# A change to a kernel

A Trainium2 kernel in raw Bass. Each change is traced through the code before it is run; then its result is given, and at the end why.

## The inputs

From the reference program:

~~~python
D_MODEL = 1024
BATCH = 1
SEQ = 256
DEPTH = 1
RET_HEADS = 8
RET_HEAD_DIM = 128
RET_WIDTH = RET_HEADS * RET_HEAD_DIM
RET_CHUNK = 128
ROPE_BASE = 10000.0
GN_EPS = 1e-5
POOL_WINDOWS = (2, 4, 8, 16)
POOL_GROUPS = len(POOL_WINDOWS)
POOL_WIDTH = D_MODEL
POOL_GROUP = POOL_WIDTH // POOL_GROUPS
N_BRANCHES = 2
IN_WIDTH = 4 * RET_WIDTH + POOL_WIDTH + N_BRANCHES * D_MODEL
N_EXPERTS = 32
TOP_K = 4
D_FF = D_MODEL
SWIGLU_ALPHA = 1.702
SWIGLU_LIMIT = 7.0
EXPERT_BLOCK = 128
PLE_DIM = 256
RMS_EPS = 1e-6
kernel_name = "hybrid_retention_pool_moe_block"
_drawn_inputs = setup_inputs
def setup_inputs(seed: int = 0) -> dict:
    key = jax.random.key(seed)
    ks = jax.random.split(key, 24)
    f32 = jnp.float32
    nrm = lambda k, shape, scale: jax.random.normal(k, shape, f32) * scale
    L = DEPTH
    return {
        "x": nrm(ks[0], (BATCH, SEQ, D_MODEL), 1.0),
        "p": nrm(ks[1], (DEPTH, BATCH, SEQ, PLE_DIM), 1.0),
        "positions": jnp.broadcast_to(jnp.arange(SEQ, dtype=jnp.int32)[None], (BATCH, SEQ)),
        "g_mix_norm": 1.0 + nrm(ks[2], (L, D_MODEL), 0.05),
        "w_in": nrm(ks[3], (L, D_MODEL, IN_WIDTH), D_MODEL ** -0.5),
        "g_ret_norm": 1.0 + nrm(ks[4], (L, RET_WIDTH), 0.05),
        "w_pool": nrm(ks[5], (L, POOL_GROUPS, POOL_GROUP, POOL_GROUP), POOL_GROUP ** -0.5),
        "pool_scale": 1.0 + nrm(ks[6], (L, POOL_WIDTH), 0.05),
        "w_branch": nrm(ks[7], (L, N_BRANCHES, RET_WIDTH, D_MODEL), RET_WIDTH ** -0.5),
        "w_out": nrm(ks[8], (L, D_MODEL, D_MODEL), D_MODEL ** -0.5),
        "g_ffn_norm": 1.0 + nrm(ks[9], (L, D_MODEL), 0.05),
        "w_router": nrm(ks[10], (L, D_MODEL, N_EXPERTS), D_MODEL ** -0.5),
        "b_router": nrm(ks[11], (L, N_EXPERTS), 0.01),
        "w_gate_up": nrm(ks[12], (L, N_EXPERTS, D_MODEL, 2 * D_FF), D_MODEL ** -0.5),
        "b_gate_up": nrm(ks[13], (L, N_EXPERTS, 2 * D_FF), 0.01),
        "w_down": nrm(ks[14], (L, N_EXPERTS, D_FF, D_MODEL), D_FF ** -0.5),
        "b_down": nrm(ks[15], (L, N_EXPERTS, D_MODEL), 0.01),
        "g_ple_norm": 1.0 + nrm(ks[16], (L, D_MODEL), 0.05),
        "w_ple_gate": nrm(ks[17], (L, D_MODEL, D_MODEL), D_MODEL ** -0.5),
        "w_ple_proj": nrm(ks[18], (L, PLE_DIM, D_MODEL), PLE_DIM ** -0.5),
        "g_final": 1.0 + nrm(ks[19], (D_MODEL,), 0.05),
    }
def setup_inputs(seed=0):
    import zlib
    import numpy as np
    out = dict(_drawn_inputs(seed))
    spreads = {}
    factors = {'b_gate_up': 8.0, 'b_down': 8.0, 'g_ple_norm': 7.371}
    for name, (base, spread) in spreads.items():
        noise = np.random.default_rng([zlib.crc32(name.encode()), seed]).standard_normal(out[name].shape)
        drawn = base * np.exp(spread * noise) if base else spread * noise
        out[name] = __import__('jax').numpy.asarray(drawn.astype(out[name].dtype))
    for name, factor in factors.items():
        out[name] = (out[name] * factor).astype(out[name].dtype)
    return out
~~~

## The kernel

This version passes the check below. Parts that the changes do not touch are left out, as marked.

~~~python
from contextlib import ExitStack
import concourse.bass as bass
from concourse import mybir
F32 = mybir.dt.float32
F32R = mybir.dt.float32r
I32 = mybir.dt.int32
ALU = mybir.AluOpType
ACT = mybir.ActivationFunctionType
AX = mybir.AxisListType
P = 128
SEQ, D = 256, 1024
TILES = SEQ // P
KD = D // P
HEADS = 8
N_EXPERTS, TOP_K = 32, 4
WINDOWS = (2, 4, 8, 16)
BLOCK = 64
# ... lines 18 to 24 left out
SLOTS, SLOT = 20, 2048
N = 512
COLUMN_BLOCKS = [0, 1, 2, 3, 4, 5, 8, 9, 6, 7, 10, 11, 12, 13]
POOL_AFTER = 12
MIXER_SLOTS = 6
# ... lines 30 to 32 left out
MIXER_CHUNKS = 2 * MIXER_BLOCKS + 1
PARTS = 4
PIECE = 2 * N
# ... lines 36 to 42 stand in the diff
FINE = 2 * KD
MIXER_BUFFERS = (8, 7, 2, 4, 6, 3, 5, "hT")
FINE_UNITS = (12, 13, 14, 15, 0, 1, 2, 3, 8, 9, 10, 11, 4, 5, 6, 7)
LATE_PLACES = (8, 3, 9)
OUTSIDE = (6, 7)
BIGS = (PAIRS - 1) * PER_TURN + DOWNS
ALL_USED = FINE + BIGS
ROUTE_TURN, BIAS_TURN, EMBED_TURN, DRAIN_TURN = 7, 8, 9, 12
PLE_BLOCK = MIXER_BLOCKS
# ... lines 52 to 79 stand in the diff
    return c + (c >= POOL_CHUNK)
def ahead(block):
    return min(PARTS * (block + 1) + PIECES, PARTS * MIXER_BLOCKS)
IDENT, INVF = 0, P
# ... lines 84 to 87 left out
EYE = IOTA + BLOCKS_MAX * BLOCK + BLOCK
DMAT = EYE + N_EXPERTS
ZETA = DMAT + HEADS * P
# ... lines 91 to 98 stand in the diff
    def __init__(self, sem, tag):
        self.onehot_ready = sem(tag + "_onehot_ready")
        self.gathered = sem(tag + "_gathered")
# ... lines 102 to 106 left out
        self.act_ready = sem(tag + "_act_ready")
# ... lines 108 to 116 left out
class Count:
    def __init__(self):
        self.n, self.base = 0, 0
    def value(self):
        return self.base + self.n
def build(nc, t):
    ctx = ExitStack()
    with ctx:
        def sem(name):
            return ctx.enter_context(nc.semaphore(name))
        def sb(name, shape, over=None, before=0):
            views = []
            if over:
                with ExitStack() as freed:
                    if before:
                        freed.enter_context(nc.sbuf_tensor(name + "_before", [P, before], F32))
                    for n, part in over:
                        views.append(freed.enter_context(nc.sbuf_tensor(n, part, F32R)))
            return [ctx.enter_context(nc.sbuf_tensor(name, shape, F32))] + views
# ... lines 136 to 138 left out
        ring, over_0, over_1, _, w_split, _, _, over_B2, over_B4, _, over_B3, over_B5, over_hT = sb("ring", [P, SLOTS, SLOT], over_ring)
        x, = sb("x", [P, TILES, D])
        xn, over_xn = sb("xn", [P, TILES, D], (("over_xn", transposed),))
        B = {i: sb(f"B{i}", [P, 2048])[0] for i in (0, 1)}
        for unit, which in enumerate(MIXER_BUFFERS, MIXER_SLOTS + PIECES):
# ... lines 144 to 146 left out
        vecs, = sb("vecs", [P, VEC_COLUMNS])
        small, = sb("small", [P, 64])
        late, = sb("late", [P, 2 * D])
# ... lines 150 to 156 left out
        ps = ctx.enter_context(nc.psum_tensor("ps", [P, 8, N], F32))
        ident = const[:, IDENT:IDENT + P]
        tri = const[:, TRI:TRI + P]
        ones = const[:, ONES:ONES + P]
        def rows(buf, width=D):
# ... lines 162 to 185 left out
        hg = B[0][:, 0:D].rearrange("p (k s) -> p k s", k=KD)
        gate, up, slot_rows = B[0][:, D:2 * D], B[1][:, 0:D], B[1][:, 0:D]
# ... lines 188 to 192 left out
        at = [0]
# ... lines 194 to 205 left out
        counts = piece(N_EXPERTS)[0:1, :].bitcast(I32)
# ... lines 207 to 209 left out
        w_router = piece(KD * N_EXPERTS).rearrange("p (k e) -> p k e", k=KD)
        b_router = piece(N_EXPERTS)
# ... lines 212 to 220 left out
        b_down = late[0:N_EXPERTS, 0:D]
        g_final = late[:, D:2 * D]
# ... lines 223 to 226 left out
        pos, ss, rstd, neg, tot = (small[:, 2 * i:2 * i + 2] for i in range(5))
# ... lines 228 to 244 left out
        ss_ready, xn_ready, xT_psum, hT_ready = map(sem, ("ss_ready", "xn_ready", "xT_psum", "hT_ready"))
# ... lines 246 to 261 left out
        first = ExpertSemaphores(sem, "first")
        more = ExpertSemaphores(sem, "more")
        more.pair_done, more.order = sem("more_pair_done"), sem("more_order")
        used = first.chunk_used
        loaded = [sem(f"loaded{i}") for i in range(PLACES)]
        fine_loaded = mixer_loaded + [sem(f"fine_loaded{i}") for i in range(MIXER_SLOTS, FINE)]
# ... lines 268 to 270 left out
        last_rows = sem("last_rows")
# ... lines 272 to 286 left out
        def is_fine(s, pair):
            return s is first and pair == 0
        def is_last_down(s, pair, down):
            return s is first and down and pair == PAIRS - 1
        def chunk_number(pair, q, down):
            turn = pair + 1 if down else pair
            if turn == PAIRS:
                return (PAIRS - 1) * PER_TURN + q
            return (turn - 1) * PER_TURN + (UPS if down else 0) + q
        def place_of(s, pair, q, down):
            if s is first:
                return RING.place[chunk_number(pair, q, down)]
            return ((UPS if down else 0) + q) % MORE_PLACES
        def fine_place(unit):
            if unit in OUTSIDE:
                return (late, B[1])[OUTSIDE.index(unit)][:, :]
            return ring[:, unit, :]
        def place(at):
            return ring[:, UNITS * at:UNITS * (at + 1), :].rearrange("p a n -> p (a n)")
# ... lines 306 to 316 stand in the diff
            return FINE + (chunk_number(pair, UPS, False) if pair else 0)
        def used_down(s, pair):
            if s is more:
                return PER_TURN * pair + PER_TURN
            return FINE + chunk_number(pair, DOWNS, True)
        def piece_of(p):
            at = PLE_RAW[p // 2 - 2 * PLE_BLOCK] if p >= PARTS * PLE_BLOCK else chunk_of(p) % MIXER_SLOTS
            return ring[:, at, (p % 2) * PIECE:(p % 2 + 1) * PIECE]
        def split_of(p):
            return w_split[:, p % PIECES, :, :]
        def piece_loaded(eng, p):
            if p >= PARTS * PLE_BLOCK:
                eng.wait_ge(xT_or_gate_loaded[p // 2 - 2 * PLE_BLOCK], 32)
            elif p == 0:
                for c in range(2):
                    eng.wait_ge(first_loaded[c], 16)
            else:
                c = chunk_of(p)
                eng.wait_ge(mixer_loaded[c % MIXER_SLOTS], 16 * (c // MIXER_SLOTS + 1))
        def turns_before(unit):
            return len(range(unit, MIXER_CHUNKS, MIXER_SLOTS)) if unit < MIXER_SLOTS else 0
        def fine_done(unit):
            return 16 * (turns_before(unit) + 1)
# ... lines 340 to 353 stand in the diff
            else:
                turn = ((UPS if down else 0) + q) // MORE_PLACES
                eng.wait_ge(fine_loaded[at], more_loads(at) * 16 * pair + fine_done(at) + 16 * (turn + 1))
        def more_loads(at):
            return len(range(at, PER_TURN, MORE_PLACES))
        def up_ready(eng, s, pair, h, c):
# ... lines 360 to 388 stand in the diff
        def _(sp):
            def load(c):
                if c >= MIXER_SLOTS:
                    former = c - MIXER_SLOTS
                    if former == POOL_CHUNK:
                        sp.wait_ge(pool_projected, 4)
                    else:
                        sp.wait_ge(lo_ready, 2 * (former - (former > POOL_CHUNK)) + 2)
                sp.dma_start(ring[:, c % MIXER_SLOTS, :], t["mixer"][c]).then_inc(mixer_loaded[c % MIXER_SLOTS], 16)
            def load_xT(part):
                sp.dma_start(xT[:, 2 * part:2 * part + 2, :], t["xT"][:, 2 * part:2 * part + 2, :]).then_inc(xT_or_gate_loaded[part], 16)
            for c in range(2):
                columns = slice(c * N, (c + 1) * N)
                sp.dma_start(ring[:, 0, columns], t["mixer"][0, :, columns]).then_inc(first_loaded[c], 16)
            load_xT(1)
            sp.dma_start(ring[:, 0, PIECE:], t["mixer"][0, :, PIECE:]).then_inc(mixer_loaded[0], 16)
# ... lines 405 to 407 left out
            for i in range(TILES):
                sp.dma_start(x[:, i, :], t["x"][0, i * P:(i + 1) * P, :]).then_inc(x_loaded[i], 16)
            for c in range(2, MIXER_CHUNKS):
                load(c)
# ... lines 412 to 434 stand in the diff
                sp.dma_start(p_in, t["p"][0, 0].rearrange("(i p) n -> p i n", p=P)).then_inc(p_loaded, 16)
            def load_early(unit):
                former = MIXER_CHUNKS - 1 - (MIXER_CHUNKS - 1 - unit) % MIXER_SLOTS
                sp.wait_ge(lo_ready, 2 * (former - 1) + 2)
                load_fine(unit)
            def wait_for_piece(unit):
                piece = PARTS * MIXER_BLOCKS - 1 - (PARTS * MIXER_BLOCKS - 1 - (unit - MIXER_SLOTS)) % PIECES
                sp.wait_ge(piece_used, piece + 1)
            sp.wait_ge(pool_psum, 4)
            load_fine(OUTSIDE[0])
            load_fine(12)
            load_early(5)
            sp.wait_ge(piece_used, PARTS * (BRANCH + 3))
# ... lines 448 to 450 left out
            sp.wait_ge(branch_read, 3)
# ... lines 452 to 454 left out
            sp.wait_ge(branch_read, 4)
            load_big(1, 0, False)
            sp.wait_ge(mT_psum, 4)
# ... lines 458 to 464 left out
            load_big(1, 1, False)
            sp.wait_ge(logitT_psum, 1)
            for q in range(len(LATE_PLACES) - 1, UPS):
# ... lines 468 to 520 stand in the diff
            for i in range(TILES):
                sp.wait_ge(scaled, i + 1)
                sp.wait_ge(out_ready, i + 1)
                sp.dma_start(t["y"][0, i * P:(i + 1) * P, :], result[:, i, :]).then_inc(stored, 16)
            sp.wait_ge(stored, 16 * TILES)
        @block.tensor
        def _(pe):
# ... lines 528 to 536 left out
            def transpose16(src, done, free=None):
                for j in range(KD // 2):
                    if free:
                        semaphore, value, per_bank = free
                        pe.wait_ge(semaphore, value + per_bank * j)
# ... lines 542 to 686 left out
            def merged_to_width(half):
                pe.wait_ge(branch_read, 2 * half + 2)
# ... lines 689 to 714 left out
            for turn in range(4):
                half, n = turn // 2, turn % 2
# ... lines 717 to 763 left out
            def gather(s, pair):
                pe.wait_ge(s.onehot_ready, pair + 1)
                for b in range(2):
                    for c in range(KD // 2):
                        for i in range(TILES):
                            k = 4 * b + c
                            last = mm(ps[:, 6 + b, c * P:(c + 1) * P],
                                      xn[:, i, k * P:(k + 1) * P],
                                      onehot[:, i, :], i == 0, i == TILES - 1)
                    last.then_inc(s.gathered, 1)
            def both(s, pair, weights, lhsT, c, width, bank, frees):
                for n in range(width // N):
# ... lines 776 to 802 stand in the diff
                    if c % 4 == 0:
                        pe.wait_ge(s.actT_ready, 2 * pair + 1 + c // 4)
                    for h in range(2):
                        down_ready(pe, s, pair, h, c)
                    both(s, pair, down_weights, lhsT, c, D, bank, c % DOWN_ROWS == DOWN_ROWS - 1)
            def scatter_weights(s, pair):
                pe.wait_ge(s.sw_ready, pair + 1)
                for i in range(TILES):
                    last = pe.transpose(ps[:, 3, i * P:(i + 1) * P], weighted[:, i, :], ident)
# ... lines 812 to 854 left out
            def pair_turn(turn, is_first=False):
# ... lines 856 to 878 left out
                lhsT = held_actT[turn - 1].rearrange("p (k s) -> p k s", k=KD) if drained else actT
                down(first, turn - 1, 4, lhsT)
# ... lines 881 to 897 stand in the diff
                up_bias(more, j)
                gate_up(more, j)
                pe.wait_ge(more.up_read, j + 1)
                scatter_weights(more, j)
                act_to_width(more, j, 6)
                down(more, j)
                scatter(more, j)
                pe.wait_ge(more.pair_done, j + 1)
            def skipped():
                for s, n in ((more.gathered, 2), (more.chunk_used, PER_TURN), (more.swt_done, 1),
                             (more.act_xposed, 2), (more.scattered, 4)):
                    pe.sem_inc(s, n)
# ... lines 910 to 931 left out
            scatter(first, PAIRS - 2)
            last_lhsT = last_actT.rearrange("p (k s) -> p k s", k=KD)
# ... lines 934 to 947 stand in the diff
            pe.wait_ge(first.acc_done, 4 * (PAIRS - 1))
            pe.wait_ge(first.st_ready, PAIRS)
# ... lines 950 to 967 left out
        def _(pool):
# ... lines 969 to 988 left out
            for i in range(TILES):
                pool.wait_ge(half_squares, TILES + i + 1)
                step(nc.gpsimd.tensor_tensor(ss[:, i:i + 1], ss[:, i:i + 1], ss_half[:, 1, i:i + 1], ALU.add))
                nc.gpsimd.tensor_tensor(rstd[:, i:i + 1], ss[:, i:i + 1], exponent[:, 0:1], ALU.pow).then_inc(rstd_ready, 1)
        @block.scalar
        def _(act_eng):
            e = act_eng
            e.dma_start(vecs[:, :], t["vectors"]).then_inc(vec_loaded, 16)
# ... lines 997 to 1009 left out
            def high(parts, psum, n, g, done, bank=4, blocks=range(KD)):
                for c in blocks:
                    if c % 2 == 0:
                        e.wait_ge(psum, n + c // 2 + 1)
                    nc.scalar.activation(parts[0][:, c, :], ps[:, bank + c // 2, (c % 2) * SEQ:(c % 2 + 1) * SEQ], ACT.Copy,
                                         scale=vecs[:, g + c:g + c + 1]).then_inc(done, 1)
            def high_x(c):
                nc.scalar.activation(hT_parts[0][:, c, :], xT[:, c, :], ACT.Copy,
                                     scale=vecs[:, G_MIX + c:G_MIX + c + 1]).then_inc(hT_hi, 1)
# ... lines 1019 to 1047 left out
            def read_block(j, dst, func):
# ... lines 1049 to 1051 left out
                for i in range(TILES):
                    nc.scalar.activation(dst[:, i, n * N:(n + 1) * N], ps[:, 2 * n + i, :], func,
                                         scale=rstd[:, i:i + 1]).then_inc(read_act, 1)
# ... lines 1055 to 1057 left out
            for j in range(4):
# ... lines 1059 to 1061 left out
                if j == 1:
                    for part in range(2):
                        e.dma_start(bias_raw[part * N_EXPERTS:(part + 1) * N_EXPERTS, :], t["b_gate_up"][0]).then_inc(bias_loaded, 16)
# ... lines 1065 to 1075 left out
            def silu_block(j):
# ... lines 1077 to 1079 left out
                for i in range(TILES):
                    nc.scalar.activation(silu_g[:, i, n * N:(n + 1) * N], ps[:, 2 * n + i, :], ACT.Sigmoid,
                                         scale=rstd[:, i:i + 1]).then_inc(sig_g, 1)
# ... lines 1083 to 1094 left out
            e.dma_start(w_router, t["w_router"][0].rearrange("(k p) n -> p k n", p=P)).then_inc(router_loaded, 16)
            e.dma_start(b_router, t["b_router"].to_broadcast([P, N_EXPERTS])).then_inc(router_loaded, 16)
# ... lines 1097 to 1105 left out
            for c in range(4):
                if c % 2 == 0:
                    e.wait_ge(xT_psum, c // 2 + 1)
                nc.scalar.activation(hT[:, c, :], ps[:, 4 + c // 2, (c % 2) * SEQ:(c % 2 + 1) * SEQ], ACT.Copy,
                                     scale=vecs[:, G_FFN + c:G_FFN + c + 1]).then_inc(hT_first, 1)
            for n in range(2):
                for i in range(TILES):
                    e.wait_ge(x_ready, TILES * n + i + 1)
                    if n:
                        e.wait_ge(ss_ready, TILES + i + 1)
                    nc.scalar.activation(gate[:, i * N:(i + 1) * N], x[:, i, n * N:(n + 1) * N], ACT.Square,
# ... lines 1117 to 1125 stand in the diff
                                     bias=neg[:, i:i + 1]).then_inc(exp_ready, 1)
            def sigmoid(s, pair):
                e.wait_ge(s.gate_ready, pair + 1)
                nc.scalar.activation(gate, gate, ACT.Sigmoid, scale=ALPHA).then_inc(s.sig_ready, 1)
            def read_actT(s, pair, bank=4):
                for half in range(2):
                    e.wait_ge(s.act_xposed, 2 * pair + half + 1)
                    nc.scalar.copy(B[1][:, D + half * N:D + (half + 1) * N], ps[:, bank + half, :]).then_inc(s.actT_ready, 1)
            def read_down(s, pair, bank=4):
                e.wait_ge(s.chunk_used, used_down(s, pair))
                nc.scalar.copy(slot_rows, two_banks(bank)).then_inc(s.os_ready, 1)
            def hold_actT(pair, bank):
                for half in range(2):
                    e.wait_ge(first.act_xposed, 2 * pair + half + 1)
                    nc.scalar.copy(held_actT[pair][:, half * N:(half + 1) * N], ps[:, bank + half, :]).then_inc(first.actT_ready, 1)
            def pair_turn(turn):
                if turn != DRAIN_TURN + 1:
                    read_actT(first, turn - 1)
                sigmoid(first, turn)
                e.wait_ge(first.act_ready, 2 * turn + 2)
# ... lines 1146 to 1152 stand in the diff
                read_down(more, j)
                e.wait_ge(more.pair_done, j + 1)
            def skipped():
                for s, n in ((more.sig_ready, 1), (more.actT_ready, 2), (more.os_ready, 1)):
                    e.sem_inc(s, n)
            sigmoid(first, 0)
            for turn in range(1, PAIRS):
# ... lines 1160 to 1163 left out
                if turn == 1:
                    e.wait_ge(used, FINE)
                    e.dma_start(b_down, t["b_down"][0]).then_inc(late_loaded, 16)
                    e.dma_start(g_final, t["g_final"].unsqueeze(0).to_broadcast([P, D])).then_inc(late_loaded, 16)
# ... lines 1168 to 1172 left out
            e.wait_ge(used, ALL_USED - DOWNS)
# ... lines 1174 to 1183 left out
            def gate_half(n, i):
# ... lines 1185 to 1188 left out
                nc.scalar.activation(ple_gate[:, n, i, :], ps[:, 4 + 2 * n + i, :], ACT.Sigmoid,
                                     scale=rstd[:, i:i + 1]).then_inc(gate_sig, 1)
# ... lines 1191 to 1196 left out
            def scale_first(i):
                e.wait_ge(scaled_gain, i + 1)
                e.wait_ge(rstd_ready, 5 + i)
                nc.scalar.activation(result[:, i, 0:N], result[:, i, 0:N], ACT.Copy, scale=rstd[:, i:i + 1]).then_inc(scaled, 1)
# ... lines 1201 to 1209 left out
        def _(dve):
            ve = nc.vector
            counts_of = {}
            order = [vec_order]
            def step(ins, s=None):
# ... lines 1215 to 1218 left out
                dve.wait_ge(s, c.value())
# ... lines 1220 to 1232 left out
            def low(parts, g, high, n, done, bank=4, blocks=range(KD)):
# ... lines 1234 to 1428 left out
            def make_weighted(s, experts, lows=(0, 0)):
                for h, (e, low) in enumerate(zip(experts, lows)):
                    for i in range(TILES):
                        last = h == 1 and i == TILES - 1
                        step(ve.tensor_scalar(weighted[:, i, h * BLOCK:(h + 1) * BLOCK],
                                              const[:, IOTA + low:IOTA + low + BLOCK],
                                              rank[:, i, bass.ds(e, 1)], comb[:, i, bass.ds(e, 1)],
                                              ALU.is_equal, ALU.mult), s.sw_ready if last else None)
# ... lines 1437 to 1443 stand in the diff
                if s is first and pair:
                    dve.wait_ge(s.act_xposed, 2 * pair)
                step(ve.tensor_scalar(gate, two_banks(0), LIMIT, None, ALU.min))
                step(ve.tensor_scalar(up, two_banks(2), LIMIT, -LIMIT, ALU.min, ALU.max), s.up_read)
            def add_and_gate(s=first):
                step(ve.scalar_tensor_tensor(up, up, 1.0, gate, ALU.add, ALU.mult), s.gate_ready)
            def finish_activation(s, pair):
                dve.wait_ge(s.sig_ready, pair + 1)
                for half in range(2):
# ... lines 1453 to 1505 left out
            pair_turn(1, is_first=True)
            def per_turn(s, order_sem):
                return {s.onehot_ready: 1, s.sw_ready: 1, s.gate_ready: 1, s.up_read: 1, s.acc_done: 4,
# ... lines 1509 to 1515 stand in the diff
                make_onehot(more, (e, e), (low, low + BLOCK))
                make_weighted(more, (e, e), (low, low + BLOCK))
                read_gather(more, j)
                clamp(more, j)
                activate(more, j)
                read_weights(more, j)
                accumulate(more, j)
                dve.sem_inc(more.pair_done, 1)
                for s, n in more_turn.items():
                    assert own(s).n == n, (s, own(s).n, n)
            def skipped():
                for s, n in more_turn.items():
                    dve.sem_inc(s, n)
                dve.sem_inc(more.pair_done, 1)
# ... lines 1530 to 1548 left out
            dve.wait_ge(used, ALL_USED)
# ... lines 1550 to 1555 left out
            dve.sem_inc(x_ready, 4)
# ... lines 1557 to 1577 left out
def constants():
# ... lines 1579 to 1586 left out
    scale = float(P) ** -0.5
# ... lines 1588 to 1596 left out
    for i, w in enumerate(WINDOWS):
        lag = pos[None, :] - pos[:, None]
        m = ((lag >= 0) & (lag < w)) / np.minimum(pos + 1, w)[None, :] - np.eye(SEQ)
        at = POOLM + 3 * P * i
        c[:, at:at + P], c[:, at + P:at + 2 * P], c[:, at + 2 * P:at + 3 * P] = m[:P, :P], m[:P, P:], m[P:, P:]
    return c
def vectors(inputs):
    import numpy as np
    words = np.zeros((P, VEC_COLUMNS), np.int32)
    def words_of(name):
# ... lines 1607 to 1614 stand in the diff
    import numpy as np
    def halves(w, columns):
        block = w.reshape(2, KD // 2, P, -1)[:, :, :, columns]
        return [half.transpose(1, 0, 2).reshape(P, SLOT) for half in block]
    w_in, w_branch, w_out, w_gate = (np.asarray(inputs[n][0]) for n in ("w_in", "w_branch", "w_out", "w_ple_gate"))
    made = []
    for j, cb in enumerate(COLUMN_BLOCKS):
        if j == POOL_AFTER:
            made.append(np.asarray(inputs["w_pool"][0]).reshape(KD, P, SEQ).transpose(1, 0, 2).reshape(P, SLOT))
        made += halves(w_in, slice(cb * N, (cb + 1) * N))
    width = [slice(n * N, (n + 1) * N) for n in range(2)]
    for unit in range(4):
        made += halves(w_branch[1 - unit % 2], width[unit // 2])
    by_width = [halves(w_out, width[n]) for n in range(2)]
    made += [by_width[n][half] for half in range(2) for n in range(2)]
    assert len(made) == MIXER_CHUNKS
# ... lines 1631 to 1637 stand in the diff
    from concourse.bass_utils import run_bass_kernel_spmd
    nc = bacc.Bacc("TRN2", target_bir_lowering=False, num_devices=1, dynamic_dma_scratch_size=1024)
# ... lines 1640 to 1645 stand in the diff
    build(nc, tensors)
    return run_bass_kernel_spmd(nc, [arrays], core_ids=[0]).results[0]["out_y"]
~~~

## The check

Each version is built for the chip and then run in the instruction-level simulator with its race detector on. The run must end, and the outputs must be finite and agree with the reference within bounds. A version can fail by a data race, a semaphore race, a deadlock, NaN or inf, wrong values, a read of memory that it has not written, or a refusal by the build. The simulator fills memory that was never written with NaN and refuses most reads of bytes that still belong to an earlier tile.

## Change 1, to the kernel above

~~~diff
--- before.py
+++ after.py
@@ -36,7 +36,7 @@
 PIECES = 6
 PAIRS = N_EXPERTS // 2
 UNITS = 2
-UP_ROWS, DOWN_ROWS = UNITS, 2 * UNITS
+UP_ROWS, DOWN_ROWS = 1, 2
 UPS, DOWNS = 2 * KD // UNITS, KD // UNITS
 PER_TURN = UPS + DOWNS
 PLACES = SLOTS // UNITS
@@ -52,28 +52,50 @@
 PROJ_UNIT, P_UNIT = 18, 19
 PLE_RAW = (4, 5, 16, 17)
 LAST_DOWN = (0, 1, 2, 3, 12, 13, 14, 15)
+LAST_DOWN_PLACES = tuple(sorted({unit // UNITS for unit in LAST_DOWN}))
 MORE_PLACES = PLACES - 1
+PAIR_LOADS = range(3 * PER_TURN, BIGS - 2 * DOWNS - 2)
 class Ring:
     def __init__(self):
-        free = [(0, at) for at in LATE_PLACES]
-        free += [(f + UNITS, FINE_UNITS[f] // UNITS) for f in range(0, FINE, UNITS) if FINE_UNITS[f] not in OUTSIDE]
-        self.place, self.free_at, self.nth = [], [], []
+        free = {at: 0 for at in LATE_PLACES}
+        free |= {FINE_UNITS[f] // UNITS: f + UNITS for f in range(0, FINE, UNITS) if FINE_UNITS[f] not in OUTSIDE}
+        order = list(free)
+        self.place, self.free_at, self.nth = [0] * BIGS, [0] * BIGS, [0] * BIGS
         had = [0] * PLACES
         self.retired = None
         for g in range(BIGS):
-            if self.retired is None and g >= (EMBED_TURN - 2) * PER_TURN and free[0][1] == PLACES - 1:
-                self.retired = (g, free.pop(0)[0])
-            last, late = g >= BIGS - DOWNS, g >= BIGS - DOWNS - 2
-            taken = next(i for i, (_, at) in enumerate(free) if not late or last == (UNITS * at in LAST_DOWN))
-            value, at = free.pop(taken)
-            had[at] += g < BIGS - DOWNS - 2
-            self.place.append(at)
-            self.free_at.append(value)
-            self.nth.append(had[at])
-            if not last:
-                free.append((FINE + g + 1, at))
-        self.raw_free = [max(value for value, at in free + [(self.retired[1], PLACES - 1)] if at == unit // UNITS)
-                         for unit in PLE_RAW]
+            if self.joined(g):
+                continue
+            last, late = g >= BIGS - DOWNS, g >= BIGS - 2 * DOWNS
+            if self.starts_two(g):
+                def freed(at):
+                    return max(free[at], free[at + 1])
+                at = min((at for at in range(0, PLACES, 2) if at in free and at + 1 in free), key=freed)
+                if self.retired is None and g >= (EMBED_TURN - 2) * PER_TURN and at == PLACES - 2:
+                    self.retired = (g, freed(at))
+                    self.raw = {PLACES - 2: freed(at)}
+                    for gone in (PLACES - 2, PLACES - 1):
+                        del free[gone]
+                        order.remove(gone)
+                    at = min((at for at in range(0, PLACES - 2, 2)), key=freed)
+                taken = [at, at + 1]
+                self.free_at[g] = freed(at)
+            else:
+                at = next(at for at in order if not late or last == (at in LAST_DOWN_PLACES))
+                taken = [at]
+                self.free_at[g] = free[at]
+            had[taken[0]] += 1
+            for i, at in enumerate(taken):
+                self.place[g + i], self.nth[g + i] = at, had[taken[0]]
+                order.remove(at)
+                free[at] = FINE + g + i + 1
+                if not last:
+                    order.append(at)
+        self.raw_free = [max(self.raw.get(unit // UNITS, 0), free.get(unit // UNITS, 0)) for unit in PLE_RAW]
+    def starts_two(self, g):
+        return g in PAIR_LOADS and g % 2 == 0
+    def joined(self, g):
+        return g % 2 == 1 and g - 1 in PAIR_LOADS
 RING = Ring()
 def chunk_of(piece):
     c = piece // 2
@@ -91,8 +113,8 @@
 XI = ZETA + HEADS
 POOLM = XI + HEADS
 N_CONST = POOLM + 3 * len(WINDOWS) * P
-G_MIX, G_RET, G_POOL, G_FFN, G_PLE, G_HG = (KD * i for i in range(6))
-POSITIONS = 6 * KD
+G_MIX, G_RET, G_POOL, G_FFN, G_PLE = (KD * i for i in range(5))
+POSITIONS = 5 * KD
 VEC_COLUMNS = POSITIONS + TILES
 WARM_UP = 8
 class ExpertSemaphores:
@@ -306,11 +328,11 @@
         def up_weights(s, pair, h, c):
             if is_fine(s, pair):
                 return fine_place(FINE_UNITS[2 * c + h])
-            at = place_of(s, pair, 2 * (c // UP_ROWS) + h, False)
-            return place(at)[:, (c % UP_ROWS) * SLOT:(c % UP_ROWS + 1) * SLOT]
+            side = h if s is first else 0
+            return place(place_of(s, pair, c, False))[:, side * SLOT:(side + 1) * SLOT]
         def down_weights(s, pair, h, c):
-            at = place_of(s, pair, 2 * (c // DOWN_ROWS) + h, True)
-            return place(at)[:, (c % DOWN_ROWS) * D:(c % DOWN_ROWS + 1) * D]
+            row = 2 * (c % DOWN_ROWS) + (h if s is first else 0)
+            return place(place_of(s, pair, c // DOWN_ROWS, True))[:, row * D:(row + 1) * D]
         def used_up(s, pair):
             if s is more:
                 return PER_TURN * pair + UPS
@@ -340,14 +362,13 @@
         late_loads = [(fine_loaded[u], fine_done(u)) for u in range(MORE_PLACES, FINE)]
         late_loads += [(s, 16) for s in (*x_loaded, early_loaded, const_loaded, vec_loaded, p_loaded, proj_loaded)]
         late_loads += [(s, 32) for s in (bias_loaded, router_loaded)]
-        late_parts = [(PAIRS - 1, False, 1)]
-        late_parts += [(pair, True, part) for pair, part in ((PAIRS - 2, 1), (PAIRS - 2, 2), (PAIRS - 2, 3))]
-        late_parts += [(PAIRS - 1, True, part) for part in range(4)]
-        late_load = dict(zip(((*which, h) for which in late_parts for h in range(2)), late_loads))
-        def late_ready(eng, pair, down, part, h):
-            semaphore, base = late_load[pair, down, part, h]
+        late_load = late_loads[:DOWNS]
+        def late_ready(eng, q):
+            semaphore, base = late_load[q]
             eng.wait_ge(semaphore, base + 16)
         def chunk_ready(eng, s, pair, q, down):
+            if s is first and RING.joined(chunk_number(pair, q, down)):
+                return
             at = place_of(s, pair, q, down)
             if s is first:
                 eng.wait_ge(loaded[at], 16 * (RING.nth[chunk_number(pair, q, down)] + (at < len(first_loaded))))
@@ -360,29 +381,30 @@
             if is_fine(s, pair):
                 unit = FINE_UNITS[2 * c + h]
                 eng.wait_ge(fine_loaded[unit], 16 * (turns_before(unit) + 1))
-            elif c % UP_ROWS == 0:
-                chunk_ready(eng, s, pair, 2 * (c // UP_ROWS) + h, False)
-            elif s is first and pair == PAIRS - 1 and c == KD - 1:
-                late_ready(eng, pair, False, 1, h)
+            elif h == 0:
+                chunk_ready(eng, s, pair, c, False)
         def down_ready(eng, s, pair, h, c):
-            if c % DOWN_ROWS == 0:
-                chunk_ready(eng, s, pair, 2 * (c // DOWN_ROWS) + h, True)
+            if h == 0 and c % DOWN_ROWS == 0:
+                chunk_ready(eng, s, pair, c // DOWN_ROWS, True)
+            elif h == 0 and is_last_down(s, pair, True):
+                late_ready(eng, c // DOWN_ROWS)
         left_body = {n: sem(f"left_body_{n}") for n in ("sp", "pe", "act", "dve")}
         def more_pairs(name, eng, body, skipped, before=None):
             top_count = eng.value_load(count_top[0:1, 0:1], min_val=0, max_val=SEQ)
             with eng.If(top_count > BLOCK):
                 if before:
                     eng.wait_ge(*before)
-                with eng.Fori(0, N_EXPERTS) as e:
-                    for half in range(2):
-                        low = (1 + 2 * half) * BLOCK
-                        n_tokens = eng.value_load(counts[0:1, bass.ds(e, 1)], min_val=0, max_val=SEQ)
-                        with eng.If(n_tokens > low):
-                            body(2 * e + half, e, low)
-                            eng.sem_inc(left_body[name], 1)
-                        with eng.Else():
-                            skipped()
-                        eng.nop()
+                with eng.Fori(0, PAIRS) as pair:
+                    for side in range(2):
+                        for half in range(2):
+                            low = (1 + 2 * half) * BLOCK
+                            n_tokens = eng.value_load(counts[0:1, bass.ds(2 * pair + side, 1)], min_val=0, max_val=SEQ)
+                            with eng.If(n_tokens > low):
+                                body(4 * pair + 2 * side + half, pair, side, low)
+                                eng.sem_inc(left_body[name], 1)
+                            with eng.Else():
+                                skipped()
+                            eng.nop()
                 eng.nop()
             eng.nop()
         @block.sync
@@ -412,23 +434,29 @@
             def load_fine(unit):
                 f = FINE_UNITS.index(unit)
                 e, c = f % 2, f // 2
-                m = c // UP_ROWS
-                w = t["w_gate_up"][0, e, UP_ROWS * P * m:UP_ROWS * P * (m + 1), :].rearrange("(p j) n -> p j n", j=UP_ROWS)
-                sp.dma_start(fine_place(unit), w[:, c % UP_ROWS, :]).then_inc(fine_loaded[unit], 16)
-            def load_up(at, m, e, signal=None):
-                w = t["w_gate_up"][0, bass.ds(e, 1), UP_ROWS * P * m:UP_ROWS * P * (m + 1), :]
-                sp.dma_start(place(at), w.rearrange("e (p j) n -> p (e j n)", j=UP_ROWS)).then_inc((signal or loaded)[at], 16)
-            def load_down(at, m, e, signal=None):
-                w = t["w_down"][0, bass.ds(e, 1), DOWN_ROWS * P * m:DOWN_ROWS * P * (m + 1), :]
-                sp.dma_start(place(at), w.rearrange("e (p j) n -> p (e j n)", j=DOWN_ROWS)).then_inc((signal or loaded)[at], 16)
-            def load_big(pair, q, down):
+                sp.dma_start(fine_place(unit), t["up"][0, c // 2, :, c % 2, e, :]).then_inc(fine_loaded[unit], 16)
+            def load_half(pair, q, down):
                 g = chunk_number(pair, q, down)
                 if g >= len(LATE_PLACES):
                     sp.wait_ge(used, RING.free_at[g])
-                if down:
-                    load_down(RING.place[g], q // 2, 2 * pair + q % 2)
-                else:
-                    load_up(RING.place[g], q // 2, 2 * pair + q % 2)
+                w = t["down"][pair, q // 2, :, 2 * (q % 2):2 * (q % 2) + 2] if down else t["up"][pair, q // 2, :, q % 2:q % 2 + 1]
+                at = RING.place[g]
+                sp.dma_start(place(at), w.rearrange("p j h n -> p (j h n)")).then_inc(loaded[at], 16)
+            def load_two(pair, q, down):
+                g = chunk_number(pair, q, down)
+                sp.wait_ge(used, RING.free_at[g])
+                at = RING.place[g]
+                to = ring[:, UNITS * at:UNITS * (at + 2), :].rearrange("p a n -> p (a n)")
+                w = t["down" if down else "up"][pair, q // 2]
+                sp.dma_start(to, w.rearrange("p j h n -> p (j h n)")).then_inc(loaded[at], 16)
+            def load_big(pair, q, down):
+                g = chunk_number(pair, q, down)
+                if g == RING.retired[0]:
+                    load_embedding()
+                if RING.starts_two(g):
+                    load_two(pair, q, down)
+                elif not RING.joined(g):
+                    load_half(pair, q, down)
             def load_embedding():
                 sp.wait_ge(used, RING.retired[1])
                 sp.dma_start(w_proj, t["w_ple_proj"][0].rearrange("(c p) n -> p c n", p=P)).then_inc(proj_loaded, 16)
@@ -468,53 +496,40 @@
                 load_big(1, q, False)
             for q in range(DOWNS):
                 load_big(0, q, True)
-            def body(j, e, low):
+            def body(j, pair, side, low):
                 for q in range(PER_TURN):
                     if q >= MORE_PLACES:
                         sp.wait_ge(more.chunk_used, PER_TURN * j + q - MORE_PLACES + 1)
+                    at = q % MORE_PLACES
                     if q < UPS:
-                        load_up(q % MORE_PLACES, q // 2, e, fine_loaded)
+                        w = t["up"][bass.ds(pair, 1), q // 2, :, q % 2, side, :]
+                        sp.dma_start(place(at)[:, 0:SLOT], w.rearrange("o p n -> p (o n)")).then_inc(fine_loaded[at], 16)
                     else:
-                        load_down(q % MORE_PLACES, (q - UPS) // 2, e, fine_loaded)
+                        m, j0 = (q - UPS) // 2, 2 * ((q - UPS) % 2)
+                        w = t["down"][bass.ds(pair, 1), m, :, j0:j0 + 2, side, :]
+                        to = place(at).rearrange("p (j h n) -> p j h n", j=2, h=2)[:, :, 0, :]
+                        sp.dma_start(to, w.rearrange("o p j n -> p (o j) n")).then_inc(fine_loaded[at], 16)
                 sp.wait_ge(more.pair_done, j + 1)
             def skipped():
                 for at in range(MORE_PLACES):
                     sp.sem_inc(fine_loaded[at], 16 * more_loads(at))
-            def load_late_down(pair, h, part):
-                at = RING.place[chunk_number(pair, 2 * (part // 2) + h, True)]
-                sp.wait_ge(used, RING.free_at[chunk_number(pair, 2 * (part // 2) + h, True)])
-                first_row, j = P * DOWN_ROWS * (part // 2), part % 2 * 2
-                w = t["w_down"][0, 2 * pair + h, first_row:first_row + P * DOWN_ROWS, :]
-                w = w.rearrange("(p j) n -> p j n", j=DOWN_ROWS)[:, j:j + 2, :]
-                to = place(at)[:, j * D:(j + 2) * D].rearrange("p (j n) -> p j n", j=2)
-                signal = loaded[at] if pair == PAIRS - 2 and part == 0 else late_load[pair, True, part, h][0]
-                sp.dma_start(to, w).then_inc(signal, 16)
-            def load_last_up(h, j):
-                g = chunk_number(PAIRS - 1, UPS - 2 + h, False)
+            def load_last_down(c):
+                g = chunk_number(PAIRS - 1, c // 2, True)
                 sp.wait_ge(used, RING.free_at[g])
-                w = t["w_gate_up"][0, N_EXPERTS - 2 + h, P * (KD - UP_ROWS):, :]
-                w = w.rearrange("(p j) n -> p j n", j=UP_ROWS)[:, j, :]
-                signal = late_load[PAIRS - 1, False, 1, h][0] if j else loaded[RING.place[g]]
-                sp.dma_start(place(RING.place[g])[:, j * SLOT:(j + 1) * SLOT], w).then_inc(signal, 16)
+                at = RING.place[g]
+                to = place(at)[:, c % 2 * 2 * D:(c % 2 + 1) * 2 * D].rearrange("p (h n) -> p h n", h=2)
+                signal = late_load[c // 2][0] if c % 2 else loaded[at]
+                sp.dma_start(to, t["down"][PAIRS - 1, c // 4, :, c % 4]).then_inc(signal, 16)
             for turn in range(2, PAIRS):
-                for q in range(UPS - 2 if turn == PAIRS - 1 else UPS):
-                    if chunk_number(turn, q, False) == RING.retired[0]:
-                        load_embedding()
+                for q in range(UPS):
                     load_big(turn, q, False)
-                for q in range(0 if turn == PAIRS - 1 else DOWNS):
-                    if chunk_number(turn - 1, q, True) == RING.retired[0]:
-                        load_embedding()
+                for q in range(DOWNS):
                     load_big(turn - 1, q, True)
                 if turn == DRAIN_TURN:
                     sp.wait_ge(route_ready, 1)
                     more_pairs("sp", sp, body, skipped, before=(used, used_down(first, DRAIN_TURN - 1)))
-            for j in range(UP_ROWS):
-                for h in range(2):
-                    load_last_up(h, j)
-            for pair in (PAIRS - 2, PAIRS - 1):
-                for part in range(4):
-                    for h in range(2):
-                        load_late_down(pair, h, part)
+            for c in range(KD):
+                load_last_down(c)
             for at, unit in enumerate(PLE_RAW):
                 sp.wait_ge(used, RING.raw_free[at])
                 sp.dma_start(ring[:, unit, :], t["mixer"][MIXER_CHUNKS + at]).then_inc(xT_or_gate_loaded[at], 16)
@@ -776,27 +791,24 @@
                     for h in range(2):
                         last = mm(ps[h * BLOCK:(h + 1) * BLOCK, bank + n, :], lhsT[:, c, h * BLOCK:(h + 1) * BLOCK],
                                   weights(s, pair, h, c)[:, n * N:(n + 1) * N], width == D and c == 0, c == KD - 1)
-                        if frees and n == width // N - 1:
+                        if frees and n == width // N - 1 and (h == 1 or is_fine(s, pair) and width == 2 * D):
                             last.then_inc(s.chunk_used, 1)
             def gate_up(s, pair):
-                per = 1 if is_fine(s, pair) else UP_ROWS
                 for c in range(KD):
-                    if s is first and pair == PAIRS - 1 and c == KD - UP_ROWS:
+                    if s is first and pair == PAIRS - 1 and c == KD - 2:
                         pe.wait_ge(first.acc_done, 4 * pair - 4)
                         act_to_width(first, pair - 1)
                     if c % 4 == 0:
                         pe.wait_ge(s.hg_ready, 2 * pair + 1 + c // 4)
                     for h in range(2):
                         up_ready(pe, s, pair, h, c)
-                    both(s, pair, up_weights, hg, c, 2 * D, 0, c % per == per - 1)
+                    both(s, pair, up_weights, hg, c, 2 * D, 0, True)
             def act_to_width(s, pair, bank=4):
                 for half in range(2):
-                    pe.wait_ge(s.act_ready, 2 * pair + (half + 1 if DOWN_ROWS == 4 else 2))
+                    pe.wait_ge(s.act_ready, 2 * pair + half + 1)
                     for j in range(4):
                         c = 4 * half + j
-                        start = DOWN_ROWS * P * (c // DOWN_ROWS)
-                        last = pe.transpose(ps[:, bank + half, j * P:(j + 1) * P],
-                                            gate[:, start + c % DOWN_ROWS:start + DOWN_ROWS * P:DOWN_ROWS], ident)
+                        last = pe.transpose(ps[:, bank + half, j * P:(j + 1) * P], gate[:, c * P:(c + 1) * P], ident)
                     last.then_inc(s.act_xposed, 1)
             def down(s, pair, bank=4, lhsT=actT):
                 for c in range(KD):
@@ -881,17 +893,14 @@
             def late_down(pair, lhsT, chunks, bank):
                 for c in chunks:
                     for h in range(2):
-                        if c == 0 and pair == PAIRS - 2:
-                            down_ready(pe, first, pair, h, c)
-                        elif c % 2 == 0:
-                            late_ready(pe, pair, True, c // 2, h)
+                        down_ready(pe, first, pair, h, c)
                     both(first, pair, down_weights, lhsT, c, D, bank, c % DOWN_ROWS == DOWN_ROWS - 1)
             pe.wait_ge(xn_ready, TILES)
             gather(first, 0)
             gate_up(first, 0)
             gather(first, 1)
             pair_turn(1, is_first=True)
-            def body(j, e, low):
+            def body(j, pair, side, low):
                 pe.wait_ge(first.acc_done, 4 * DRAIN_TURN)
                 pe.wait_ge(first.actT_ready, 2 * (DRAIN_TURN + 1))
                 gather(more, j)
@@ -934,14 +943,14 @@
             late_down(PAIRS - 1, last_lhsT, range(4), 0)
             scatter_weights(first, PAIRS - 1)
             late_down(PAIRS - 1, last_lhsT, range(4, 6), 0)
-            for h in range(2):
-                late_ready(pe, PAIRS - 1, True, 3, h)
+            for c in (6, 7):
+                down_ready(pe, first, PAIRS - 1, 0, c)
             for n in range(2):
                 for c in (6, 7):
                     for h in range(2):
                         last = mm(ps[h * BLOCK:(h + 1) * BLOCK, n, :], last_lhsT[:, c, h * BLOCK:(h + 1) * BLOCK],
                                   down_weights(first, PAIRS - 1, h, c)[:, n * N:(n + 1) * N], False, c == KD - 1)
-                        if n and c == KD - 1:
+                        if n and h and c == KD - 1:
                             last.then_inc(used, 1)
                 if n == 0:
                     last.then_inc(half_down, 1)
@@ -1117,9 +1126,7 @@
                                          accum_out=ss_half[:, n, i:i + 1]).then_inc(ss_ready, 1)
             e.wait_ge(rstd_ready, 3)
             for i in range(TILES):
-                in_order = x[:, i, :].rearrange("p (m q j) -> p m j q", q=P, j=UP_ROWS)
-                by_block = xn[:, i, :].rearrange("p (m j q) -> p m j q", q=P, j=UP_ROWS)
-                nc.scalar.activation(by_block, in_order, ACT.Copy, scale=rstd[:, i:i + 1]).then_inc(xn_ready, 1)
+                nc.scalar.activation(xn[:, i, :], x[:, i, :], ACT.Copy, scale=rstd[:, i:i + 1]).then_inc(xn_ready, 1)
             e.wait_ge(exp_in, 1)
             for i in range(TILES):
                 nc.scalar.activation(expo[:, i, :], logit[:, i, 0:N_EXPERTS], ACT.Exp,
@@ -1146,7 +1153,7 @@
                 if turn == PAIRS - 1:
                     hold_actT(turn, 6)
                 read_down(first, turn - 1)
-            def body(j, ex, low):
+            def body(j, pair, side, low):
                 e.wait_ge(first.scattered, 4 * DRAIN_TURN)
                 sigmoid(more, j)
                 read_actT(more, j, 6)
@@ -1437,7 +1444,7 @@
             def read_gather(s, pair):
                 for b in range(2):
                     dve.wait_ge(s.gathered, 2 * pair + b + 1)
-                    g = vecs[:, G_HG + 4 * b:G_HG + 4 * b + 4]
+                    g = vecs[:, G_FFN + 4 * b:G_FFN + 4 * b + 4]
                     step(ve.tensor_tensor(hg[:, 4 * b:4 * b + 4, :], bank_cols(6 + b, 4), across(g, P), ALU.mult), s.hg_ready)
             def clamp(s, pair):
                 dve.wait_ge(s.chunk_used, used_up(s, pair))
@@ -1509,7 +1516,8 @@
                         s.act_ready: 2, s.hg_ready: 2, s.st_ready: 1, s.sel_ready: 1,
                         order_sem: 3 + 3 + 1 + 1}
             more_turn = per_turn(more, more.order)
-            def body(j, e, low):
+            def body(j, pair, side, low):
+                e = 2 * pair + side
                 for s, n in more_turn.items():
                     own(s).n, own(s).base = 0, j * n
                 select_bias(more, (e, e))
@@ -1607,8 +1615,6 @@
         return np.ascontiguousarray(inputs[name][0], np.float32).view(np.int32)
     for i, name in enumerate(("g_mix_norm", "g_ret_norm", "pool_scale", "g_ffn_norm", "g_ple_norm")):
         words[:, KD * i:KD * (i + 1)] = words_of(name).reshape(KD, P).T
-    by_row = words_of("g_ffn_norm").reshape(KD // UP_ROWS, P, UP_ROWS)
-    words[:, G_HG:G_HG + KD] = by_row.transpose(1, 0, 2).reshape(P, KD)
     words[:, POSITIONS:] = np.asarray(inputs["positions"][0], np.int32).reshape(TILES, P).T
     return words.view(np.float32)
 def chunks(inputs):
@@ -1631,7 +1637,11 @@
     for n in range(2):
         made += halves(w_gate, width[n])
     return np.ascontiguousarray(np.stack(made))
-_INS = ["x", "p", "w_router", "b_router", "w_gate_up", "b_gate_up", "w_down", "b_down", "w_ple_proj", "g_final"]
+_INS = ["x", "p", "w_router", "b_router", "b_gate_up", "b_down", "w_ple_proj", "g_final"]
+def by_pairs(w, rows):
+    import numpy as np
+    w = np.asarray(w).reshape(PAIRS, 2, KD // rows, rows, P, -1)
+    return np.ascontiguousarray(w.transpose(0, 2, 4, 3, 1, 5))
 def kernel(**inputs):
     import numpy as np
     import concourse.bacc as bacc
@@ -1640,6 +1650,7 @@
     arrays = {f"in_{n}": np.ascontiguousarray(inputs[n]) for n in _INS}
     arrays["in_const"], arrays["in_vectors"], arrays["in_mixer"] = constants(), vectors(inputs), chunks(inputs)
     arrays["in_xT"] = np.ascontiguousarray(inputs["x"][0].T.reshape(KD, P, SEQ).transpose(1, 0, 2))
+    arrays["in_up"], arrays["in_down"] = by_pairs(inputs["w_gate_up"][0], 2), by_pairs(inputs["w_down"][0], 4)
     tensors = {n[3:]: nc.dram_tensor(n, a.shape, mybir.dt.from_np(a.dtype), kind="ExternalInput").ap()
                for n, a in arrays.items()}
     tensors["y"] = nc.dram_tensor("out_y", (1, SEQ, D), F32, kind="ExternalOutput").ap()
~~~

### Trace

1. The diff in order.
- `UP_ROWS, DOWN_ROWS = 1, 2`, and `Ring` hands out neighbouring places for `PAIR_LOADS`.
- `G_HG` leaves `vecs`, so `POSITIONS` moves.
- `up_weights` and `down_weights` put both experts of a pair in one place.
- `late_load` becomes a list of four. `chunk_ready` skips joined chunks. The ready helpers act at `h == 0`.
- `more_pairs` loops over pairs and sides.
- SP gets new loaders from `t["up"]` and `t["down"]`, and a new tail.
- PE: the `chunk_used` increment, `act_to_width` columns, `late_down`, last down.
- ScalarE writes `xn` in natural order. VectorE takes gains from `G_FFN`.
- Host: `by_pairs`, `_INS`.

2. Constants. PLACES is 10, UPS 8, DOWNS 4, PER_TURN 12, FINE 16, BIGS 15*12+4 = 184 and ALL_USED 200. `PAIR_LOADS` is 36..173. `LAST_DOWN_PLACES` is (0, 1, 6, 7).

3. Ring, first trips. `order` is [8,3,9,6,7,0,1,4,5,2], with free values 0,0,0,2,4,6,8,10,12,14. Chunks 0..35 rotate through it. At g=36 the pair maxima are (0,1) 52, (2,3) 48, (4,5) 45, (6,7) 51, (8,9) 49, so places 4 and 5 are taken. The cycle is then 4,2,8,6,0.

4. Ring, middle. Pair (8,9) comes at g = 40, 50, ..., 80, 90. At 90 it is retired with value 16+81+1 = 98, and g=90 takes 6. The deletions from `free` and `order` precede the second `min`, whose range ends at 6. The cycle is then 6,0,4,2.

5. Ring, end. 166 takes 4, 168 takes 2, 170 takes 6, 172 takes 0. `order` is [4,5,2,3,6,7,0,1], so 174 takes 4 and 175 takes 5. Chunks 176..179 must avoid the last-down places and take 2,3,4,5, free at 185,186,191,192. Chunks 180..183 take 6,7,0,1, free at 187..190. Each value refers to an earlier chunk's use, so no load waits for its own or a later use.

6. Does `used` still count one per chunk? Fine up: `h == 1 or is_fine(...) and width == 2 * D` gives 2 per c, 16 in all. Other ups give 8 (h=1 only). Downs give 4, at odd c. Pair 0's down has width D, so it also gives 4. The last down gives 2, 1, then one from `if n and h and c == KD - 1`. The total is 200, which `dve.wait_ge(used, ALL_USED)` needs.

7. Is the h=0 matmul covered by an increment on h=1 alone? By the Trainium skill's page on TensorE, matmuls start and complete in program order, so the last one's increment covers its earlier neighbours. Both the reuse of a place and the clamp's PSUM read rest on this.

8. Joined chunks. `load_two` sends one DMA into places at and at+1 and increments `loaded[at]` by 16. `nth[g] = had[taken[0]]` counts exactly those. PE waits at even g and returns at odd g. Turns start at multiples of 12 and downs at +8, so even g matches even q, and PE reaches the even chunk first. `free_at` is the maximum of both places, so neither half is overwritten early. Two loads never fly on one `loaded` semaphore, since the next waits for `used`.

9. Contents. `by_pairs` gives [pair, m, p, j, h, n], with row (rows*m+j)*128+p. Up: c = 2m+j, 2*2048 words per place, and `side * SLOT` selects the expert. Down: c = 4m+j, a place holds two j by two h by 1024, and row `2 * (c % 2) + h` matches. `load_two` covers 8192 words, exactly two places. `load_fine` takes [0, c//2, :, c%2, e], which is the same row order.

10. Does the contraction order agree? Weights are now in plain rows, `xn` is natural, and hg chunk k holds features 128k+p with gain column `G_FFN + k`, which the host fills by `reshape(KD, P).T`. `gate[:, c*P:(c+1)*P]` pairs with down rows 128c+p. Half 0 reads columns 0..511, the same range as DOWN_ROWS 4 read before, so waiting for `half + 1` keeps its meaning.

11. Positions. Device and host both use `POSITIONS` = 40, and `VEC_COLUMNS` is 42 on both sides.

12. Tail. `load_last_down(c)`: even c signals `loaded[at]` with `had` now counted for 180..183. Odd c signals `fine_loaded[9..12]`, whose base is 16, and PE waits for 32. The overflow path signals only `fine_loaded` 0..8, so nothing else meets that wait. For c = 6, 7 PE calls `down_ready` with h=0: one chunk wait (183) and one late wait. 175 and 176..183 are not joined, since 174 lies outside the range.

13. Could SP and PE stall each other? Load 176 waits 185 and 179 waits 192, both reached inside `gate_up(first, 15)`, whose own chunks 168..175 were loaded earlier. Loads 180..183 wait at most 190. Raw gate chunks wait 193 for units 4, 5 (the use of 176 in place 2) and 98 for 16, 17. No cycle appears.

14. Embedding. `load_big` calls `load_embedding` at g=90, turn 8 up q=6, waiting for 98. Units 18, 19 lie in place 9, freed by then. The overflow path touches places 0..8 only.

15. Overflow. SP waits for 160, the use of chunk 143. 144 is even, so no pair straddles the drain. j = 4*pair+2*side+half is the old 2e+half, with e = 2*pair+side. Loads fill `[:, 0:SLOT]` and the h=0 rows at 0 and 2D; the readers use side 0 and row 2*(c%2), the bytes written. Both branches keep their counts. Merging the size-one `o` in `rearrange` resembles the earlier `(e j n)`.

16. Late readers of places 2..5, such as the reused `w_split`, are partly left out. ScalarE's printed wait `used >= ALL_USED - DOWNS` = 196 comes after every use of 176..179, and last-down places exclude 2..5.

17. Weighing. No fault was met. The riskiest new access is the odd half of a two-place load, which has no wait of its own. It is closed by `loaded[at]`, waited for at the even chunk on the same PE queue, and by `freed(at)` taking the maximum. What remains uncertain is left-out lines that might use a removed name, and builder limits on the four unrolled bodies. The forecast is a pass.

Verdict before the run: it passes the check (chance of passing: 87 in 100).

### Result

The version passed the check.

## Why change 1 passed

A near version failed with a data race:

~~~text
PsumBankConflict: PSUM bank conflict (core 0): DVE READ(ps) and the earlier PE WRITE(ps) both use PSUM bank 1, partitions 64-95, and nothing orders them: the earlier instruction is PE instruction #3253 and engine DVE is only synchronized with PE instructions through #3252.
Prior Instruction I-5543 :  PE Matmult out=[dt.float32@ps_set+262656:[[4096, 64], [1, 512]]] in=[dt.float32@ring_set+7680:[[40960, 128], [1, 512]], dt.float32@ring_set+39872:[[40960, 128], [1, 64]]] start_tensor_calc=False stop_tensor_calc=True tile_size=(128, 64) tile_position=(0, 64)  update:S[first_chunk_used]++1
[cut]
~~~

From that version to this one:

~~~diff
--- before.py
+++ after.py
@@ -951,5 +951,5 @@
                         last = mm(ps[h * BLOCK:(h + 1) * BLOCK, n, :], last_lhsT[:, c, h * BLOCK:(h + 1) * BLOCK],
                                   down_weights(first, PAIRS - 1, h, c)[:, n * N:(n + 1) * N], False, c == KD - 1)
-                        if n and c == KD - 1:
+                        if n and h and c == KD - 1:
                             last.then_inc(used, 1)
                 if n == 0:
~~~

The place most likely to break is the count on `used`. Since one chunk now holds both experts' rows, each non-fine chunk must increment once, after the second expert's matmul. The printed loops give 16 fine + 120 up + 60 down + 4 last down = 200, which is `ALL_USED`. `if n and h and c == KD - 1` supplies the last of them on the h=1 matmul of bank 1. By the Trainium skill's TensorE page, matmuls complete in program order, so that increment also covers the h=0 one.

The near version lacked `h`. The h=0 matmul already brought `used` to 200, and h=1 made it 201. `dve.wait_ge(used, ALL_USED)` could pass while h=1 still wrote partitions 64 up of bank 1. The message agrees: PE #3253 has `tile_position=(0, 64)` and itself updates `first_chunk_used`, yet DVE is synchronized only through #3252, by count and order the h=0 matmul. The DVE read is in left-out lines, but the message names both sides. The rule, that two engines on one bank and quadrant need an order, is in the message and the PSUM page. The pass settles nothing about the chip.

The trace in hindsight. The forecast was right. Step 6 decided it: its total of 200, with the last increment given by `if n and h and c == KD - 1`, is the line on which the near version fails, and step 7 gives the completion order that makes one increment cover both matmuls. The ring walk recounts: 98 at retirement, 185, 186, 191 and 192 for chunks 176 to 179, 187 to 190 for the last four. Step 17 ranked the joined load as the riskiest access; the near run shows the final increment to be at least as fragile. Step 16 rested partly on left-out lines. The result settles for this run its doubts about removed names and builder limits. Whether the checked inputs enter the overflow bodies is not shown.

To carry over. When one buffer comes to hold what two loop sides used separately, recount every increment of its release semaphore, the hand-written final one included, and check that the increment that meets the waited total sits on the last matmul before the reader.
